# A change to a kernel

A Trainium2 kernel in raw Bass for eight cores. Each change is traced through the code before it is run; then its result is given, and at the end why.

## The inputs

From the reference program:

~~~python
D_MODEL = 2048
BATCH = 8
SEQ = 4096
DEPTH = 1
DEC_BATCH = 16
DEC_SEQ = 2048
MIX_WIDTH = D_MODEL
HEAD_DIM = 128
ATTN_WIDTH = MIX_WIDTH // 2
N_HEADS = ATTN_WIDTH // HEAD_DIM
N_KV = 2
GROUP = N_HEADS // N_KV
KV_WIDTH = N_KV * HEAD_DIM
WINDOW = 128
BLOCK = 128
ROPE_THETA = 10000.0
GMLP_WIDTH = MIX_WIDTH - ATTN_WIDTH
GMLP_HEAD_DIM = 128
N_GMLP_HEADS = GMLP_WIDTH // GMLP_HEAD_DIM
CHUNK = 128
PLE_DIM = 256
EPS = 1e-6
IN_SPLITS = (
    ATTN_WIDTH,
    ATTN_WIDTH + KV_WIDTH,
    ATTN_WIDTH + 2 * KV_WIDTH,
    2 * ATTN_WIDTH + 2 * KV_WIDTH,
    2 * ATTN_WIDTH + 2 * KV_WIDTH + GMLP_WIDTH,
    2 * ATTN_WIDTH + 2 * KV_WIDTH + 2 * GMLP_WIDTH,
)
IN_WIDTH = 2 * ATTN_WIDTH + 2 * KV_WIDTH + 3 * GMLP_WIDTH
def setup_inputs(seed: int = 0) -> dict:
    key = jax.random.key(seed)
    ks = jax.random.split(key, 16)
    f = jnp.float32
    nrm = jax.random.normal
    return {
        "x_prompt": nrm(ks[0], (BATCH, SEQ, D_MODEL), f),
        "x_sample": nrm(ks[1], (DEC_BATCH, DEC_SEQ, D_MODEL), f),
        "p_prompt": nrm(ks[2], (DEPTH, BATCH, SEQ, PLE_DIM), f),
        "p_sample": nrm(ks[3], (DEPTH, DEC_BATCH, DEC_SEQ, PLE_DIM), f),
        "pre_norm_g": 1.0 + 0.05 * nrm(ks[4], (DEPTH, D_MODEL), f),
        "w_in": nrm(ks[5], (DEPTH, D_MODEL, IN_WIDTH), f) * D_MODEL ** -0.5,
        "attn_sink": 0.5 * nrm(ks[6], (DEPTH, N_HEADS), f),
        "gmlp_ln_g": 1.0 + 0.05 * nrm(ks[7], (DEPTH, GMLP_WIDTH), f),
        "gmlp_ln_b": 0.02 * nrm(ks[8], (DEPTH, GMLP_WIDTH), f),
        "gmlp_ws": nrm(ks[9], (DEPTH, N_GMLP_HEADS, CHUNK, CHUNK), f) * CHUNK ** -0.5,
        "gmlp_bs": 1.0 + 0.05 * nrm(ks[10], (DEPTH, N_GMLP_HEADS, CHUNK), f),
        "w_out": nrm(ks[11], (DEPTH, MIX_WIDTH, D_MODEL), f) * MIX_WIDTH ** -0.5,
        "post_norm_g": 1.0 + 0.05 * nrm(ks[12], (DEPTH, D_MODEL), f),
        "w_pe": nrm(ks[13], (DEPTH, PLE_DIM, D_MODEL), f) * PLE_DIM ** -0.5,
        "w_pg": nrm(ks[14], (DEPTH, D_MODEL, D_MODEL), f) * D_MODEL ** -0.5,
    }
~~~

## The kernel

This version passes the check below. Parts that the changes do not touch are left out, as marked.

~~~python
import math
from contextlib import ExitStack
import numpy as np
import concourse.bass as bass
import concourse.mybir as mybir
from concourse.bass_utils import run_bass_kernel_spmd
F32 = mybir.dt.float32
BF16 = mybir.dt.bfloat16
AF = mybir.ActivationFunctionType
ALU = mybir.AluOpType
AX = mybir.AxisListType
D = 2048
INW = 5632
NB = 4
EPS = 1e-6
SCALE = 128.0 ** -0.5
WIN_ORDER = [2, 0, 1, 7, 8, 3, 4, 5, 6, 9, 10]
class Gate:
    def __init__(self, eng):
        self.eng = eng
        self.passed = {}
    def wait_ge(self, sem, value):
        if value > self.passed.get(sem.name, 0):
            self.passed[sem.name] = value
            self.eng.wait_ge(sem, value)
def build(seqs, rows_a, rows_b):
    nc = bass.Bass("TRN2", target_bir_lowering=False)
    def din(name, shape):
        return nc.dram_tensor(name, shape, F32, kind="ExternalInput").ap()
    xin = {"a": din("xa", [rows_a, D]), "b": din("xb", [rows_b, D])}
    pin = {"a": din("pa", [rows_a, 256]), "b": din("pb", [rows_b, 256])}
    yout = {"a": nc.dram_tensor("ya", [rows_a, D], F32, kind="ExternalOutput").ap(),
            "b": nc.dram_tensor("yb", [rows_b, D], F32, kind="ExternalOutput").ap()}
# ... lines 34 to 45 left out
    win_s = nc.dram_tensor("win_s", [11, 128, 8192], BF16).ap()
    wout_s = nc.dram_tensor("wout_s", [4, 128, 8192], BF16).ap()
    wpg_s = nc.dram_tensor("wpg_s", [4, 128, 8192], BF16).ap()
    wpe_s = nc.dram_tensor("wpe_s", [4, 128, 1024], BF16).ap()
    with ExitStack() as st:
        st.enter_context(nc.allow_non_contiguous_dma(reason="tiny per-partition parameter loads"))
        def sb(name, shape, dt):
            return st.enter_context(nc.sbuf_tensor("sb_" + name, shape, dt))
        def sem(name):
            return st.enter_context(nc.semaphore(name))
# ... lines 56 to 83 left out
        PT = PTt[:, :].rearrange("p (u j c) -> p u j c", u=2, j=3)
# ... lines 85 to 101 left out
        mf = sb("mf", [128, 128], F32)
        mhalf = sb("mhalf", [128, 4], F32)
        esink = sb("esink", [128, 8], F32)
        lng = sb("lng", [128, 8], F32)
        lnb = sb("lnb", [128, 8], F32)
        stt = sb("stt", [128, 64], F32)
        wr = sb("wr", [128, 2, 8192], BF16)
        wpe = sb("wpe", [128, 2, 1024], BF16)
        psum = [st.enter_context(nc.psum_tensor("ps%d" % i, [128, 512], F32)) for i in range(8)]
        psb = [p[:, :].bitcast(BF16) for p in psum]
        bs_bc = tmpA[:, :, :].rearrange("p s c -> p (s c)")
        wsf = sg[:, :, :].rearrange("p s (h q) -> p (s h) q", h=4)
        wsb = qr[:, :, :].rearrange("p s (h q) -> p (s h) q", h=4)
        C_SSQX, C_RX = 0, 6
        C_GSUM, C_GSSQ, C_GMEAN, C_GMSQ, C_GR = 12, 20, 24, 28, 32
        C_YSSQ, C_YT, C_YR = 36, 52, 56
        def col(c):
            return stt[:, c:c + 1]
        w_in_v = w_in.rearrange("(kc p) n -> p kc n", p=128)
        w_out_v = w_out.rearrange("(kc p) n -> p kc n", p=128)
        w_pg_v = w_pg.rearrange("(kc p) n -> p kc n", p=128)
        w_pe_v = w_pe.rearrange("(kc p) n -> p kc n", p=128)
        bank_full = [sem("bank_full%d" % i) for i in range(8)]
        bank_taken = [sem("bank_taken%d" % i) for i in range(8)]
        setup_in = sem("setup_in")
        pool_setup = sem("pool_setup")
        act_setup = sem("act_setup")
        dve_setup = sem("dve_setup")
        wr_kept = [sem("wr_kept%d" % i) for i in range(2)]
        wpe_kept = [sem("wpe_kept%d" % i) for i in range(2)]
        wr_cast = [sem("wr_cast%d" % i) for i in range(2)]
        wpe_cast = [sem("wpe_cast%d" % i) for i in range(2)]
        wr_in = [sem("wr_in%d" % i) for i in range(2)]
        wpe_in = [sem("wpe_in%d" % i) for i in range(2)]
        xh_in = [sem("xh_in%d" % i) for i in range(2)]
        xr_in = [sem("xr_in%d" % i) for i in range(4)]
        cs_in = sem("cs_in")
        pf_in = sem("pf_in")
        out_done = [sem("out_done%d" % i) for i in range(4)]
        x_ssq = sem("x_ssq")
        x_var = sem("x_var")
        x_sd = sem("x_sd")
        x_rms = sem("x_rms")
        hb_done = sem("hb_done")
        qr_done = sem("qr_done")
        masked = sem("masked")
        gv_ssq = sem("gv_ssq")
        g_var = sem("g_var")
        g_sd = sem("g_sd")
        g_rstd = sem("g_rstd")
        nn_done = sem("nn_done")
        gg_done = sem("gg_done")
        am_att = sem("am_att")
        am_sp = sem("am_sp")
        y_var = sem("y_var")
        y_sd = sem("y_sd")
        x1_done = sem("x1_done")
        x1b_done = sem("x1b_done")
        p_cast = sem("p_cast")
        y_out = sem("y_out")
        dve_step = sem("dve_step")
        tiles = []
        for (which, row0, nblk) in seqs:
            for b0 in range(0, nblk, NB):
                hl = 1 if b0 > 0 else 0
                hr = 1 if b0 + NB < nblk else 0
                tiles.append(dict(which=which, row0=row0, b0=b0, hl=hl, hr=hr, nkv=NB + hl + hr))
        NT = len(tiles)
        KV0, ROPE0, MASK0 = [0], [0], [0]
        def near(T, ui):
            own = T["hl"] + ui % NB
            return own, [s for s in (own - 1, own, own + 1) if 0 <= s < T["nkv"]]
        for T in tiles:
            KV0.append(KV0[-1] + T["nkv"])
            ROPE0.append(ROPE0[-1] + T["nkv"] + 8)
            MASK0.append(MASK0[-1] + sum(len(near(T, ui)[1]) - 1 for ui in range(8)))
        def masks_up_to(t, ui):
            return MASK0[t] + sum(len(near(tiles[t], u)[1]) - 1 for u in range(ui + 1))
        def rope_slot(t, r):
            T = tiles[t]
            return r if r < T["nkv"] else T["hl"] + (r - T["nkv"]) % NB
        def rope_before(t, r):
            half = rope_slot(t, r) % 2
            n = ROPE0[t] + r - 1
            while n >= 0:
                u = max(i for i in range(NT) if ROPE0[i] <= n)
                if rope_slot(u, n - ROPE0[u]) % 2 == half:
                    return u, n - ROPE0[u]
                n -= 1
            return None
        def h_block(n):
            u = max(i for i in range(NT) if KV0[i] <= n)
            return u, n - KV0[u]
        def h_slots(t):
            done = {g: [] for g in range(17)}
            begun = {g: [] for g in range(17)}
            if t + 1 < NT:
                left, pend = list(range(tiles[t + 1]["nkv"])), []
                for g in range(0, 16, 2):
                    if len(pend) >= 2:
# ... lines 202 to 208 left out
        def rows(T, s):
            r0 = T["row0"] + (T["b0"] + s) * 128
            return slice(r0, r0 + 128)
        def piece_in(n):
            if n < NP:
                return wr_cast[n % 2], 16 * (n // 2 + 1)
            return wr_in[n % 2], 16 * (n // 2 + 1 - (10 if n % 2 == 0 else 9))
        def wpe_loaded(m):
            if m < 4:
                return wpe_cast[m % 2], 16 * (m // 2 + 1)
            return wpe_in[m % 2], 16 * (m // 2 - 1)
        PS = {}
        block = st.enter_context(nc.Block())
        def filled(g, key):
            bank, use = PS[key]
            g.wait_ge(bank_full[bank], use + 1)
            return bank
        def taken(g, key):
            bank, use = PS[key]
            g.wait_ge(bank_taken[bank], use + 1)
        PIECES = ["kv", "q0", "q1", "vg0", "vg1", "ga0", "ga1", "u0", "u1", "gg0", "gg1",
                  "w0", "w1", "w2", "w3", "pg0", "pg1", "pg2", "pg3"]
        NP = len(PIECES)
        def last_key(n):
            t, pi = divmod(n, NP)
            name = PIECES[pi]
            if name == "kv":
                return ("kv", t, tiles[t]["nkv"] - 1)
            if name[0] == "q":
                return ("q", t, int(name[1]), 3)
            if name[:2] == "vg":
                return ("vg", t, int(name[2]), 3)
            if name[0] == "w":
                return ("w", t, int(name[1]), 3)
            if name[:2] == "pg":
                return ("pga", t, int(name[2]), 3)
            return (name[:-1], t, 4 * int(name[-1]) + 3)
        @block.tensor
        def _(eng):
            g = Gate(eng)
            def take(key):
                n = len(PS)
                bank, use = n % 8, n // 8
                PS[key] = (bank, use)
                g.wait_ge(bank_taken[bank], use)
                return bank
            def weights(t, pi):
                n = t * NP + pi
                g.wait_ge(*piece_in(n))
                return n % 2
            def transposes(key, src, n, out_bank):
                for c in range(n):
                    ins = eng.transpose(out=psb[out_bank][:, c * 128:(c + 1) * 128], in_=src(c), identity=ident[:, :])
                ins.then_inc(bank_full[out_bank], 1)
            def h_transposes(t, s):
                i = (KV0[t] + s) % 2
                for half in range(2):
                    k = take(("h", t, s, half))
                    g.wait_ge(hb_done, KV0[t] + s + 1)
                    transposes(None, lambda c: hb[:, i, (half * 8 + c) * 128:(half * 8 + c + 1) * 128], 8, k)
            def rope_transposes(t, r, nh):
                k = take(("rt", t, r))
                g.wait_ge(qr_done, ROPE0[t] + r + 1)
                qs = rope_slot(t, r) % 2
                transposes(None, lambda h: qr[:, qs, h * 128:(h + 1) * 128], nh, k)
            def mm_tok(t, key, ws, slot):
                k = take(key)
                taken(g, ("h", t, slot, 0))
                taken(g, ("h", t, slot, 1))
                for kc in range(16):
                    ins = eng.matmul(psum[k][:, :], lhsT=hT[:, kc, slot * 128:(slot + 1) * 128],
                                     rhs=wr[:, ws, kc * 512:(kc + 1) * 512], start=(kc == 0), stop=(kc == 15))
                ins.then_inc(bank_full[k], 1)
            def mm_feat(t, key, ws, cg):
                k = take(key)
                c0 = tiles[t]["hl"] * 128
                for kc in range(16):
                    ins = eng.matmul(psum[k][:, :], lhsT=wr[:, ws, kc * 512 + cg * 128:kc * 512 + (cg + 1) * 128],
                                     rhs=hT[:, kc, c0:c0 + 512], start=(kc == 0), stop=(kc == 15))
                ins.then_inc(bank_full[k], 1)
            def att_qk(t, ui):
                T = tiles[t]
# ... lines 291 to 301 left out
            def att_pv(t, ui):
                T = tiles[t]
# ... lines 304 to 323 left out
            for half in range(2):
                k = take(("wsum", half))
                taken(g, "wsT")
                eng.matmul(psum[k][:, :], lhsT=ones[:, :],
                           rhs=wsT[:, 4 * half:4 * half + 4, :].rearrange("p h q -> p (h q)"),
                           start=True, stop=True).then_inc(bank_full[k], 1)
            for s in range(tiles[0]["nkv"]):
                h_transposes(0, s)
            for t, T in enumerate(tiles):
                nkv, hl = T["nkv"], T["hl"]
                ws = weights(t, 0)
# ... lines 335 to 338 left out
                for gr in range(2):
                    ws = weights(t, 1 + gr)
                    for b in range(NB):
                        mm_tok(t, ("q", t, gr, b), ws, hl + b)
                        r = nkv + 4 * gr + b
                        rope_transposes(t, r - 1, 2 if r == nkv else 4)
                for half in range(2):
                    ws = weights(t, 3 + half)
# ... lines 347 to 391 left out
                    for half in range(2):
                        k = take(("x", t, b, half))
                        g.wait_ge(x1b_done, 4 * t + b + 1)
                        transposes(None, lambda c: x1b[b % 2][:, (half * 8 + c) * 128:(half * 8 + c + 1) * 128], 8, k)
                done, begun = h_slots(t)
                for i in range(4):
                    ws = weights(t, 15 + i)
                    m = 4 * t + i
                    for b in range(NB):
                        k_a, k_b = take(("pga", t, i, b)), take(("pgb", t, i, b))
                        taken(g, ("x", t, b, 0))
                        taken(g, ("x", t, b, 1))
                        for kc in range(16):
                            ins = eng.matmul(psum[k_a][:, :], lhsT=x1T[:, kc, b * 128:(b + 1) * 128],
                                             rhs=wr[:, ws, kc * 512:(kc + 1) * 512], start=(kc == 0), stop=(kc == 15))
                        ins.then_inc(bank_full[k_a], 1)
                        g.wait_ge(*wpe_loaded(m))
                        taken(g, ("p", t))
                        for c in range(2):
                            ins = eng.matmul(psum[k_b][:, :], lhsT=pT[:, c, b * 128:(b + 1) * 128],
                                             rhs=wpe[:, m % 2, c * 512:(c + 1) * 512], start=(c == 0), stop=(c == 1))
                        ins.then_inc(bank_full[k_b], 1)
                        for s in done[4 * i + b]:
                            h_transposes(t + 1, s)
                for s in done[16]:
                    h_transposes(t + 1, s)
        @block.scalar
        def _(eng):
            g = Gate(eng)
            def out_of(key, ins):
                ins.then_inc(bank_taken[PS[key][0]], 1)
            def h_begin(t, s):
                n = KV0[t] + s
                i = n % 2
                g.wait_ge(xh_in[i], 16 * (n // 2 + 1))
                if n >= 2:
                    filled(g, ("h", *h_block(n - 2), 1))
                if t > 0:
                    g.wait_ge(x1_done, 4 * t)
                eng.activation(out=hb[:, i, :], in_=xh[:, i, :], func=AF.Square,
                               accum_out=col(C_SSQX + s)).then_inc(x_ssq, 1)
                g.wait_ge(x_var, n + 1)
                eng.sqrt(out=col(C_RX + s), in_=col(C_RX + s)).then_inc(x_sd, 1)
            def h_out(t, s):
                key = ("h", t, s, 0)
                k = filled(g, key)
                if t > 0:
                    g.wait_ge(x1_done, 4 * t)
                out_of(key, eng.copy(out=hT[:, 0:8, s * 128:(s + 1) * 128],
                                     in_=psb[k][:, :].rearrange("p (c t) -> p c t", c=8)))
            def rope_out(t, r):
                T = tiles[t]
                key = ("rt", t, r)
                k = filled(g, key)
                if r < T["nkv"]:
                    nh, dst = 2, kT[:, :, r * 128:(r + 1) * 128]
                else:
                    gr, b = divmod(r - T["nkv"], 4)
                    nh, dst = 4, qT[:, 4 * gr:4 * gr + 4, b * 128:(b + 1) * 128]
                out_of(key, eng.copy(out=dst, in_=psb[k][:, 0:nh * 128].rearrange("p (h t) -> p h t", h=nh)))
            def exps(t, ui):
                T = tiles[t]
                own, js = near(T, ui)
                if ui >= 2:
                    filled(g, ("d", t, ui - 2))
                elif t > 0:
                    filled(g, ("x", t - 1, 2, 1))
                for jj in range(len(js)):
                    key = ("qk", t, ui, jj)
                    k = filled(g, key)
                    out_of(key, eng.activation(out=PT[:, ui % 2, jj, :], in_=psum[k][:, :], func=AF.Exp, scale=SCALE))
            g.wait_ge(setup_in, 16 * N_SETUP)
            eng.activation(out=esink[:, :], in_=esink[:, :], func=AF.Exp).then_inc(act_setup, 1)
            k = filled(g, "wsT")
            out_of("wsT", eng.copy(out=wsT[:, :, :].rearrange("p h q -> p (h q)"), in_=psb[k][:, :]))
            for s in range(tiles[0]["nkv"]):
                h_begin(0, s)
                h_out(0, s)
            for t, T in enumerate(tiles):
                nkv = T["nkv"]
                if t > 0:
                    filled(g, ("x", t - 1, 3, 1))
                    filled(g, ("pgb", t - 1, 3, 3))
                for s in range(1, nkv):
                    rope_out(t, s - 1)
                for gr in range(2):
                    for b in range(NB):
                        rope_out(t, nkv + 4 * gr + b - 1)
                g.wait_ge(hb_done, KV0[t + 1])
                for half in range(2):
                    for b in range(NB):
                        key = ("vg", t, half, b)
                        k = filled(g, key)
                        out_of(key, eng.activation(out=gv[:, b, half * 512:(half + 1) * 512], in_=psum[k][:, :],
                                                   func=AF.Gelu, accum_out=col(C_GSUM + 2 * b + half)))
                        if half == 0 and b == 0:
                            rope_out(t, nkv + 7)
                        if half == 1:
                            taken(g, ("vg", t, 0, b))
                            taken(g, ("vg", t, 1, b))
                            eng.activation(out=junk[:, :], in_=gv[:, b, :], func=AF.Square,
                                           accum_out=col(C_GSSQ + b)).then_inc(gv_ssq, 1)
                g.wait_ge(g_var, t + 1)
                gr_ = stt[:, C_GR:C_GR + 4]
                eng.sqrt(out=gr_, in_=gr_).then_inc(g_sd, 1)
                hooks = {"ga0": [0, 1], "ga1": [2, 3], "u0": [4, 5], "u1": [6, 7], "gg0": [], "gg1": []}
                for pi in range(5, 11):
                    name = PIECES[pi]
                    qk = hooks[name]
                    for cg in range(4):
                        if cg == 2 and qk:
                            exps(t, qk[0])
                        h = 4 * int(name[-1]) + cg
                        key = (name[:-1], t, h)
                        k = filled(g, key)
                        if name[:-1] == "ga":
                            out_of(key, eng.activation(out=gaT[:, h, :], in_=psum[k][:, :], func=AF.Silu))
                        elif name[:-1] == "u":
                            out_of(key, eng.activation(out=uT[:, h, :], in_=psum[k][:, :], func=AF.Gelu))
                        else:
                            n = 8 * t + h
                            if n >= 2:
                                g.wait_ge(gg_done, n - 1)
                            out_of(key, eng.activation(out=sg[:, cg % 2, :], in_=psum[k][:, :], func=AF.Silu))
                    if qk:
                        exps(t, qk[1])
                for i in range(4):
                    for b in range(NB):
                        key = ("w", t, i, b)
                        if t > 0:
                            g.wait_ge(out_done[b], 16 * t)
                        k = filled(g, key)
                        eng.copy(out=ys[:, b, i * 512:(i + 1) * 512], in_=psum[k][:, :])
                        js = b % 2
                        if 4 * i + b >= 2:
                            taken(g, ("w", t, (4 * i + b - 2) // 4, (b - 2) % 4))
                        out_of(key, eng.activation(out=junk[:, js * 512:(js + 1) * 512], in_=psum[k][:, :],
                                                   func=AF.Square, accum_out=col(C_YSSQ + 4 * b + i)))
                key = ("p", t)
                k = filled(g, key)
                filled(g, ("qk", t, 7, len(near(T, 7)[1]) - 1))
                out_of(key, eng.copy(out=pT.rearrange("p c t -> p (c t)"), in_=psb[k][:, :]))
                def cast(b):
                    g.wait_ge(x1_done, 4 * t + b + 1)
                    if b >= 2:
                        filled(g, ("x", t, b - 2, 1))
                    else:
                        filled(g, ("d", t, 7))
                    eng.copy(out=x1b[b % 2], in_=ys[:, b, :]).then_inc(x1b_done, 1)
                g.wait_ge(am_sp, 8 * t + 8)
                cast(0)
                for b in range(NB):
                    if b + 1 < NB:
                        cast(b + 1)
                    for half in range(2):
                        key = ("x", t, b, half)
                        k = filled(g, key)
                        out_of(key, eng.copy(out=x1T[:, half * 8:half * 8 + 8, b * 128:(b + 1) * 128],
                                             in_=psb[k][:, :].rearrange("p (c t) -> p c t", c=8)))
                done, begun = h_slots(t)
                filled(g, ("sp", t, 3, 1))
                for i in range(4):
                    for b in range(NB):
                        n = 4 * i + b
                        key = ("pga", t, i, b)
                        k = filled(g, key)
                        if n >= 2:
                            taken(g, ("pgb", t, (n - 2) // 4, (n - 2) % 4))
                        out_of(key, eng.activation(out=sig[:, n % 2, :], in_=psum[k][:, :], func=AF.Sigmoid))
                        for s in done[n]:
                            h_out(t + 1, s)
                        for s in begun[n]:
                            h_begin(t + 1, s)
                for s in done[16]:
                    h_out(t + 1, s)
        @block.vector
        def _(eng):
            g = Gate(eng)
            steps = [0]
            def out_of(key, ins):
                ins.then_inc(bank_taken[PS[key][0]], 1)
            def step(ins):
                ins.then_inc(dve_step, 1)
                steps[0] += 1
            def after_step():
                g.wait_ge(dve_step, steps[0])
            def h_begin(t, s):
                n = KV0[t] + s
                g.wait_ge(x_ssq, n + 1)
                eng.tensor_scalar(out=col(C_RX + s), in0=col(C_SSQX + s), scalar1=1.0 / D, scalar2=EPS,
                                  op0=ALU.mult, op1=ALU.add).then_inc(x_var, 1)
                g.wait_ge(x_sd, n + 1)
                eng.reciprocal(out=col(C_RX + s), in_=col(C_RX + s)).then_inc(x_rms, 1)
                g.wait_ge(x_rms, n + 1)
                eng.scalar_tensor_tensor(out=hb[:, n % 2, :], in0=xh[:, n % 2, :], scalar=col(C_RX + s), in1=preg[:, :],
                                         op0=ALU.mult, op1=ALU.mult).then_inc(hb_done, 1)
            def h_out(t, s):
                key = ("h", t, s, 1)
                k = filled(g, key)
                out_of(key, eng.tensor_copy(out=hT[:, 8:16, s * 128:(s + 1) * 128],
                                            in_=psb[k][:, :].rearrange("p (c t) -> p c t", c=8)))
            def rope(t, r, key, nh, release):
                slot = rope_slot(t, r)
                w = nh * 128
                k = filled(g, key)
                psv = psum[k][:, 0:w].rearrange("p (h t d) -> p h t d", h=nh, t=2)
                av = ropeA[:, 0:w].rearrange("p (h t d) -> p h t d", h=nh, t=2)
                bv = ropeB[:, 0:w].rearrange("p (h t d) -> p h t d", h=nh, t=2)
                cosb = cs[:, slot, 0:64]
                sinb = cs[:, slot, 64:128]
                g.wait_ge(qr_done, ROPE0[t] + r)
                g.wait_ge(cs_in, 16 * (t + 1))
                eng.tensor_tensor(out=av, in0=psv, in1=cosb.unsqueeze(1).unsqueeze(1).to_broadcast([128, nh, 2, 64]),
                                  op=ALU.mult)
                eng.tensor_tensor(out=bv[:, :, 0, :], in0=psv[:, :, 1, :],
                                  in1=sinb.unsqueeze(1).to_broadcast([128, nh, 64]), op=ALU.mult)
                ins = eng.tensor_tensor(out=bv[:, :, 1, :], in0=psv[:, :, 0, :],
                                        in1=sinb.unsqueeze(1).to_broadcast([128, nh, 64]), op=ALU.mult)
                if release:
                    out_of(key, ins)
                return k
            def att_out(t, ui):
                gr, n = ui // NB, ui % NB
                rs = ui % 2
                key = ("d", t, ui)
                k_d = filled(g, key)
                for h in range(4):
                    ins = eng.tensor_scalar(out=Rr[:, rs, h * 128:(h + 1) * 128], in0=psum[k_d][:, h * 128:(h + 1) * 128],
                                            scalar1=esink[:, 4 * gr + h:4 * gr + h + 1], scalar2=None, op0=ALU.add)
                out_of(key, ins)
                taken(g, key)
                step(eng.reciprocal(out=Rr[:, rs, :], in_=Rr[:, rs, :]))
                key = ("o", t, ui)
                k_o = filled(g, key)
                after_step()
# ... lines 627 to 634 left out
            eng.tensor_copy(out=wsb, in_=wsf).then_inc(dve_setup, 1)
            for half in range(2):
                key = ("wsum", half)
                k = filled(g, key)
                for h4 in range(4):
                    h = 4 * half + h4
                    ins = eng.scalar_tensor_tensor(out=Bias[:, h, :], in0=psum[k][:, h4 * 128:(h4 + 1) * 128],
                                                   scalar=lnb[:, h:h + 1], in1=bs_bc[:, h * 128:(h + 1) * 128],
                                                   op0=ALU.mult, op1=ALU.add)
                out_of(key, ins)
            g.wait_ge(act_setup, 1)
            for s in range(tiles[0]["nkv"]):
                h_begin(0, s)
                h_out(0, s)
            for t, T in enumerate(tiles):
                nkv = T["nkv"]
                if t > 0:
                    filled(g, ("x", t - 1, 3, 1))
                for s in range(nkv):
                    key = ("kv", t, s)
                    k = rope(t, s, key, 2, False)
                    out_of(key, eng.tensor_copy(out=vv[:, s, :], in_=psum[k][:, 256:512]))
                for gr in range(2):
                    for b in range(NB):
                        rope(t, nkv + 4 * gr + b, ("q", t, gr, b), 4, True)
                gs = stt[:, C_GSUM:C_GSUM + 8].rearrange("p (b t) -> p b t", t=2)
                mean = stt[:, C_GMEAN:C_GMEAN + 4]
                msq = stt[:, C_GMSQ:C_GMSQ + 4]
                gr_ = stt[:, C_GR:C_GR + 4]
                gssq = stt[:, C_GSSQ:C_GSSQ + 4]
                g.wait_ge(gv_ssq, 4 * t + 4)
                step(eng.tensor_tensor(out=mean, in0=gs[:, :, 0], in1=gs[:, :, 1], op=ALU.add))
                after_step()
                step(eng.tensor_scalar(out=mean, in0=mean, scalar1=1.0 / 1024, scalar2=None, op0=ALU.mult))
                after_step()
                step(eng.tensor_tensor(out=msq, in0=mean, in1=mean, op=ALU.mult))
                after_step()
                step(eng.scalar_tensor_tensor(out=gr_, in0=gssq, scalar=1.0 / 1024, in1=msq, op0=ALU.mult, op1=ALU.subtract))
                after_step()
                eng.tensor_scalar(out=gr_, in0=gr_, scalar1=EPS, scalar2=None, op0=ALU.add).then_inc(g_var, 1)
                g.wait_ge(g_sd, t + 1)
                eng.reciprocal(out=gr_, in_=gr_).then_inc(g_rstd, 1)
                g.wait_ge(g_rstd, t + 1)
                for b in range(NB):
                    eng.tensor_scalar(out=nn[:, b, :], in0=gv[:, b, :], scalar1=stt[:, C_GMEAN + b:C_GMEAN + b + 1],
                                      scalar2=stt[:, C_GR + b:C_GR + b + 1],
                                      op0=ALU.subtract, op1=ALU.mult).then_inc(nn_done, 1)
                hooks = {"ga0": [], "ga1": [0, 1], "u0": [2, 3], "u1": [4, 5], "gg0": [6, 7], "gg1": []}
                for pi in range(5, 11):
                    name = PIECES[pi]
                    pv = hooks[name]
                    for cg in range(4):
                        if cg in (1, 3) and len(pv) > cg // 2:
                            att_out(t, pv[cg // 2])
                        if name[:-1] == "gg":
                            h = 4 * int(name[-1]) + cg
                            taken(g, ("u", t, h))
                            taken(g, ("gg", t, h))
                            eng.tensor_tensor(out=uT[:, h, :], in0=uT[:, h, :], in1=sg[:, cg % 2, :],
                                              op=ALU.mult).then_inc(gg_done, 1)
                for b in range(NB):
                    for hq in range(2):
                        key = ("sp", t, b, hq)
                        rs = hq
                        k = filled(g, key)
                        for h in range(4):
                            hh = 4 * hq + h
                            ins = eng.scalar_tensor_tensor(out=tmpA[:, rs, h * 128:(h + 1) * 128],
                                                           in0=psum[k][:, h * 128:(h + 1) * 128], scalar=lng[:, hh:hh + 1],
                                                           in1=Bias[:, hh, :], op0=ALU.mult, op1=ALU.add)
                        out_of(key, ins)
                        taken(g, key)
                        g.wait_ge(gg_done, 8 * t + 4 * hq + 4)
                        eng.tensor_tensor(out=amT[:, 8 + 4 * hq:8 + 4 * hq + 4, b * 128:(b + 1) * 128],
                                          in0=tmpA[:, rs, :].rearrange("p (h q) -> p h q", h=4),
                                          in1=uT[:, 4 * hq:4 * hq + 4, b * 128:(b + 1) * 128],
                                          op=ALU.mult).then_inc(am_sp, 1)
                yt = stt[:, C_YT:C_YT + 4]
                yr = stt[:, C_YR:C_YR + 4]
                taken(g, ("w", t, 3, 3))
                step(eng.reduce_sum(out=yt, in_=stt[:, C_YSSQ:C_YSSQ + 16].rearrange("p (b i) -> p b i", i=4), axis=AX.X))
                after_step()
                eng.tensor_scalar(out=yr, in0=yt, scalar1=1.0 / D, scalar2=EPS, op0=ALU.mult, op1=ALU.add).then_inc(y_var, 1)
                g.wait_ge(y_sd, t + 1)
                for b in range(NB):
                    step(eng.scalar_tensor_tensor(out=ys[:, b, :], in0=ys[:, b, :], scalar=col(C_YR + b), in1=postg[:, :],
                                                  op0=ALU.mult, op1=ALU.mult))
                    g.wait_ge(xr_in[b], 16 * (t + 1))
# ... lines 723 to 732 left out
                                                      op=ALU.mult))
                        taken(g, key)
                        g.wait_ge(x1b_done, 4 * t + 4)
                        eng.tensor_tensor(out=ys[:, b, i * 512:(i + 1) * 512], in0=ys[:, b, i * 512:(i + 1) * 512],
                                          in1=tmp2[:, n % 2, :], op=ALU.add).then_inc(y_out, 1)
                        for s in done[n]:
                            h_out(t + 1, s)
                        for s in begun[n]:
                            h_begin(t + 1, s)
                for s in done[16]:
                    h_out(t + 1, s)
        @block.gpsimd
        def _(eng):
            g = Gate(eng)
            n_setup = [0]
            def setup(ins):
                ins.then_inc(pool_setup, 1)
                n_setup[0] += 1
                g.wait_ge(pool_setup, n_setup[0])
            for (dst, sign, cmp) in ((ident, -1, ALU.is_equal), (maskP, -1, ALU.is_ge), (maskN, 1, ALU.is_ge)):
                setup(eng.memset(mf[:, :], 1.0))
                setup(eng.affine_select(out=mf[:, :], in_=mf[:, :], pattern=[[sign, 128]], compare_op=cmp,
                                        fill=0.0, base=0, channel_multiplier=-sign))
                setup(eng.tensor_copy(out=dst[:, :], in_=mf[:, :]))
            setup(eng.memset(ones[:, :], 1.0))
            setup(eng.memset(mhalf[:, :], -0.5))
            def rope_add(t, r, key, nh):
                w = nh * 128
                qs = rope_slot(t, r) % 2
                av = ropeA[:, 0:w].rearrange("p (h t d) -> p h t d", h=nh, t=2)
                bv = ropeB[:, 0:w].rearrange("p (h t d) -> p h t d", h=nh, t=2)
                qv = qr[:, qs, 0:w].rearrange("p (h t d) -> p h t d", h=nh, t=2)
                before = rope_before(t, r)
                if before is not None:
                    filled(g, ("rt", *before))
                else:
                    filled(g, "wsT")
                taken(g, key)
                eng.tensor_tensor(out=qv[:, :, 0, :], in0=av[:, :, 0, :], in1=bv[:, :, 0, :], op=ALU.subtract)
                eng.tensor_tensor(out=qv[:, :, 1, :], in0=av[:, :, 1, :], in1=bv[:, :, 1, :],
                                  op=ALU.add).then_inc(qr_done, 1)
            def cast_in(n):
                if n >= 2:
                    filled(g, last_key(n - 2))
                    g.wait_ge(wr_kept[n % 2], 16 * (n // 2))
                if n < 11:
                    src = w_in_v[:, :, WIN_ORDER[n] * 512:(WIN_ORDER[n] + 1) * 512]
                elif n < 15:
                    src = w_out_v[:, :, (n - 11) * 512:(n - 10) * 512]
                else:
                    src = w_pg_v[:, :, (n - 15) * 512:(n - 14) * 512]
                eng.dma_start(out=wr[:, n % 2, :].rearrange("p (k c) -> p k c", k=16), in_=src).then_inc(wr_cast[n % 2], 16)
            def cast_in_pe(m):
                if m >= 2:
                    filled(g, ("pgb", 0, m - 2, 3))
                    g.wait_ge(wpe_kept[m % 2], 16 * (m // 2))
                eng.dma_start(out=wpe[:, m % 2, :].rearrange("p (k c) -> p k c", k=2),
                              in_=w_pe_v[:, :, m * 512:(m + 1) * 512]).then_inc(wpe_cast[m % 2], 16)
            cast_in(0)
            for t, T in enumerate(tiles):
                if t == 0:
                    cast_in(1)
                for s in range(T["nkv"]):
                    rope_add(t, s, ("kv", t, s), 2)
                for gr in range(2):
                    if t == 0:
                        cast_in(2 + gr)
                    for b in range(NB):
                        rope_add(t, T["nkv"] + 4 * gr + b, ("q", t, gr, b), 4)
                if t == 0:
                    for n in range(4, 7):
                        cast_in(n)
                for ui in range(8):
                    if t == 0 and ui in (2, 4, 6):
                        cast_in(6 + ui // 2)
                    own, js = near(T, ui)
                    for jj, s in enumerate(js):
                        if s != own:
                            m = maskP if s < own else maskN
                            taken(g, ("qk", t, ui, jj))
                            pv = PT[:, ui % 2, jj, :].rearrange("p (h q) -> p h q", h=4)
                            eng.tensor_tensor(out=pv, in0=pv, in1=m[:, :].unsqueeze(1).to_broadcast([128, 4, 128]),
                                              op=ALU.mult).then_inc(masked, 1)
                if t == 0:
                    for n in range(10, 16):
                        cast_in(n)
                    cast_in_pe(0)
                    cast_in_pe(1)
                g.wait_ge(pf_in, 16 * (t + 1))
                eng.tensor_copy(out=pbb, in_=pf).then_inc(p_cast, 1)
                g.wait_ge(y_var, t + 1)
                yr = stt[:, C_YR:C_YR + 4]
                eng.tensor_tensor(out=yr, in0=yr, in1=mhalf[:, :], op=ALU.pow).then_inc(y_sd, 1)
                if t == 0:
                    cast_in(16)
                    for i in range(1, 4):
                        if 16 + i < NP:
                            cast_in(16 + i)
                        if i + 1 < 4:
                            cast_in_pe(i + 1)
        @block.sync
        def _(eng):
            g = Gate(eng)
            def load_cs(t):
                T = tiles[t]
                pos0 = (T["b0"] - T["hl"]) * 128
                if t > 0:
                    taken(g, ("q", t - 1, 1, 3))
                eng.dma_start(out=cs[:, 0:T["nkv"], :],
                              in_=cs_d[pos0:pos0 + T["nkv"] * 128, :].rearrange("(s p) c -> p s c", p=128)).then_inc(cs_in, 16)
            def load_xh(t, s):
                T = tiles[t]
                n = KV0[t] + s
                if t > 0:
                    filled(g, ("w", t - 1, 3, 3))
                if n >= 2:
                    g.wait_ge(hb_done, n - 1)
                eng.dma_start(out=xh[:, n % 2, :], in_=xin[T["which"]][rows(T, s - T["hl"]), :]).then_inc(xh_in[n % 2], 16)
            def load_piece(n):
                t, pi = divmod(n, NP)
                if pi < 11:
                    src = win_s[WIN_ORDER[pi], :, :]
                else:
                    src = wout_s[pi - 11, :, :] if pi < 15 else wpg_s[pi - 15, :, :]
                filled(g, last_key(n - 2))
                g.wait_ge(wr_kept[0], 16 * 10)
                g.wait_ge(wr_kept[1], 16 * 9)
                eng.dma_start(out=wr[:, n % 2, :], in_=src).then_inc(wr_in[n % 2], 16)
            def keep_piece(n):
                if n < 11:
                    dst = win_s[WIN_ORDER[n], :, :]
                else:
                    dst = wout_s[n - 11, :, :] if n < 15 else wpg_s[n - 15, :, :]
                g.wait_ge(wr_cast[n % 2], 16 * (n // 2 + 1))
                eng.dma_start(out=dst, in_=wr[:, n % 2, :]).then_inc(wr_kept[n % 2], 16)
            def keep_wpe(m):
                g.wait_ge(wpe_cast[m % 2], 16 * (m // 2 + 1))
                eng.dma_start(out=wpe_s[m, :, :], in_=wpe[:, m % 2, :]).then_inc(wpe_kept[m % 2], 16)
            def load_wpe(t, i):
                m = 4 * t + i
                if m >= 2:
                    filled(g, ("pgb", (m - 2) // 4, (m - 2) % 4, 3))
                g.wait_ge(wpe_kept[0], 32)
                g.wait_ge(wpe_kept[1], 32)
                eng.dma_start(out=wpe[:, m % 2, :], in_=wpe_s[i, :, :]).then_inc(wpe_in[m % 2], 16)
# ... lines 878 to 886 left out
            load_cs(0)
            for s in range(tiles[0]["nkv"]):
                load_xh(0, s)
            for t, T in enumerate(tiles):
                for pi, name in enumerate(PIECES):
                    n = t * NP + pi
                    if t == 0:
                        keep_piece(n)
                        if pi >= 15:
                            keep_wpe(pi - 15)
                    if n + 1 >= NP and n + 1 < NT * NP:
                        load_piece(n + 1)
                    if name == "w0":
# ... lines 900 to 923 left out
            for b in range(NB):
                g.wait_ge(out_done[b], 16 * NT)
    return nc
N_SETUP = 21
def _cs_table():
    inv = 1.0 / (10000.0 ** (np.arange(0, 128, 2, dtype=np.float32) / np.float32(128)))
    ang = np.arange(4096, dtype=np.float32)[:, None] * inv[None, :].astype(np.float32)
    return np.concatenate([np.cos(ang), np.sin(ang)], axis=1).astype(np.float32)
_NC_CACHE = {}
def _weights_map(pre_norm_g, w_in, attn_sink, gmlp_ln_g, gmlp_ln_b, gmlp_ws, gmlp_bs, w_out, post_norm_g, w_pe, w_pg):
    c = np.ascontiguousarray
    return {
        "w_in": c(w_in[0]), "w_out": c(w_out[0]), "w_pg": c(w_pg[0]), "w_pe": c(w_pe[0]),
        "pre_g": c(pre_norm_g[0:1]), "post_g": c(post_norm_g[0:1]), "sink": c(attn_sink[0:1]),
        "ln_g": c(gmlp_ln_g[0:1]), "ln_b": c(gmlp_ln_b[0:1]), "ws": c(gmlp_ws[0]),
        "bs": c(gmlp_bs[0].reshape(1, 1024)), "cs": _cs_table(),
    }
# ... lines 941 to 965 left out
~~~

## The check

Each version is built for the chip and then run in the instruction-level simulator with its race detector on. The run must end, and the outputs must be finite and agree with the reference within bounds. A version can fail by a data race, a semaphore race, a deadlock, NaN or inf, wrong values, a read of memory that it has not written, or a refusal by the build. The simulator fills memory that was never written with NaN and refuses most reads of bytes that still belong to an earlier tile.

## Change 1, to the kernel above

~~~diff
--- before.py
+++ after.py
@@ -141,14 +141,12 @@
         x_ssq = sem("x_ssq")
         x_var = sem("x_var")
         x_sd = sem("x_sd")
-        x_rms = sem("x_rms")
         hb_done = sem("hb_done")
         qr_done = sem("qr_done")
         masked = sem("masked")
         gv_ssq = sem("gv_ssq")
         g_var = sem("g_var")
         g_sd = sem("g_sd")
-        g_rstd = sem("g_rstd")
         nn_done = sem("nn_done")
         gg_done = sem("gg_done")
         am_att = sem("am_att")
@@ -430,8 +428,6 @@
                     g.wait_ge(x1_done, 4 * t)
                 eng.activation(out=hb[:, i, :], in_=xh[:, i, :], func=AF.Square,
                                accum_out=col(C_SSQX + s)).then_inc(x_ssq, 1)
-                g.wait_ge(x_var, n + 1)
-                eng.sqrt(out=col(C_RX + s), in_=col(C_RX + s)).then_inc(x_sd, 1)
             def h_out(t, s):
                 key = ("h", t, s, 0)
                 k = filled(g, key)
@@ -491,9 +487,6 @@
                             taken(g, ("vg", t, 1, b))
                             eng.activation(out=junk[:, :], in_=gv[:, b, :], func=AF.Square,
                                            accum_out=col(C_GSSQ + b)).then_inc(gv_ssq, 1)
-                g.wait_ge(g_var, t + 1)
-                gr_ = stt[:, C_GR:C_GR + 4]
-                eng.sqrt(out=gr_, in_=gr_).then_inc(g_sd, 1)
                 hooks = {"ga0": [0, 1], "ga1": [2, 3], "u0": [4, 5], "u1": [6, 7], "gg0": [], "gg1": []}
                 for pi in range(5, 11):
                     name = PIECES[pi]
@@ -581,8 +574,6 @@
                 eng.tensor_scalar(out=col(C_RX + s), in0=col(C_SSQX + s), scalar1=1.0 / D, scalar2=EPS,
                                   op0=ALU.mult, op1=ALU.add).then_inc(x_var, 1)
                 g.wait_ge(x_sd, n + 1)
-                eng.reciprocal(out=col(C_RX + s), in_=col(C_RX + s)).then_inc(x_rms, 1)
-                g.wait_ge(x_rms, n + 1)
                 eng.scalar_tensor_tensor(out=hb[:, n % 2, :], in0=xh[:, n % 2, :], scalar=col(C_RX + s), in1=preg[:, :],
                                          op0=ALU.mult, op1=ALU.mult).then_inc(hb_done, 1)
             def h_out(t, s):
@@ -673,8 +664,6 @@
                 after_step()
                 eng.tensor_scalar(out=gr_, in0=gr_, scalar1=EPS, scalar2=None, op0=ALU.add).then_inc(g_var, 1)
                 g.wait_ge(g_sd, t + 1)
-                eng.reciprocal(out=gr_, in_=gr_).then_inc(g_rstd, 1)
-                g.wait_ge(g_rstd, t + 1)
                 for b in range(NB):
                     eng.tensor_scalar(out=nn[:, b, :], in0=gv[:, b, :], scalar1=stt[:, C_GMEAN + b:C_GMEAN + b + 1],
                                       scalar2=stt[:, C_GR + b:C_GR + b + 1],
@@ -771,6 +760,10 @@
                 eng.tensor_tensor(out=qv[:, :, 0, :], in0=av[:, :, 0, :], in1=bv[:, :, 0, :], op=ALU.subtract)
                 eng.tensor_tensor(out=qv[:, :, 1, :], in0=av[:, :, 1, :], in1=bv[:, :, 1, :],
                                   op=ALU.add).then_inc(qr_done, 1)
+            def h_rms(t, s):
+                n = KV0[t] + s
+                g.wait_ge(x_var, n + 1)
+                eng.tensor_tensor(out=col(C_RX + s), in0=col(C_RX + s), in1=mhalf[:, 0:1], op=ALU.pow).then_inc(x_sd, 1)
             def cast_in(n):
                 if n >= 2:
                     filled(g, last_key(n - 2))
@@ -789,6 +782,8 @@
                 eng.dma_start(out=wpe[:, m % 2, :].rearrange("p (k c) -> p k c", k=2),
                               in_=w_pe_v[:, :, m * 512:(m + 1) * 512]).then_inc(wpe_cast[m % 2], 16)
             cast_in(0)
+            for s in range(tiles[0]["nkv"]):
+                h_rms(0, s)
             for t, T in enumerate(tiles):
                 if t == 0:
                     cast_in(1)
@@ -802,6 +797,9 @@
                 if t == 0:
                     for n in range(4, 7):
                         cast_in(n)
+                g.wait_ge(g_var, t + 1)
+                gr_ = stt[:, C_GR:C_GR + 4]
+                eng.tensor_tensor(out=gr_, in0=gr_, in1=mhalf[:, :], op=ALU.pow).then_inc(g_sd, 1)
                 for ui in range(8):
                     if t == 0 and ui in (2, 4, 6):
                         cast_in(6 + ui // 2)
@@ -830,6 +828,9 @@
                             cast_in(16 + i)
                         if i + 1 < 4:
                             cast_in_pe(i + 1)
+                if t + 1 < NT:
+                    for s in range(tiles[t + 1]["nkv"]):
+                        h_rms(t + 1, s)
         @block.sync
         def _(eng):
             g = Gate(eng)
~~~

### Trace

1. The hunks, in order.
   - Semaphores `x_rms` and `g_rstd` are removed.
   - ScalarE `h_begin` loses its wait on `x_var` and the sqrt into `col(C_RX + s)`.
   - ScalarE loses the wait on `g_var` and the sqrt into `C_GR`.
   - VectorE `h_begin` loses the reciprocal and the `x_rms` wait. It still waits `x_sd`.
   - VectorE loses the `C_GR` reciprocal and the `g_rstd` wait. It still waits `g_sd`.
   - GpSimd gains `h_rms`, which waits `x_var`, does a pow with `mhalf[:, 0:1]` and increments `x_sd`.
   - GpSimd calls `h_rms(0, s)` for every slot after `cast_in(0)`.
   - GpSimd gains the `C_GR` pow, between `wait_ge(g_var, t + 1)` and the `g_sd` increment, after the rope adds.
   - GpSimd calls `h_rms(t + 1, s)` at the end of each tile, after the `cast_in(16)` block.

2. Legality and values. `pow` with in1 from `mhalf` stands in the old code for `yr`, on [128, 4] fp32 SBUF. The new operands are [128, 1] and [128, 4] fp32 columns of `stt`, also SBUF, so no PSUM is touched. `mhalf` is filled by `setup(eng.memset(mhalf[:, :], -0.5))`, and `setup` waits on `pool_setup` after each instruction, so the bytes are written first. The base is a mean square plus EPS, or a variance plus EPS, and its power -0.5 equals the reciprocal of the square root.

3. Do removed waits expose the `hb` or `C_RX` bytes? ScalarE writes Square into `hb[:, i, :]` and increments `x_ssq`. VectorE waits `x_ssq` n + 1, writes `C_RX` and increments `x_var`. GpSimd waits that, then increments `x_sd`, and VectorE then writes `hb`. Every link is a semaphore attached to the producer. For n = 0, 1, 2 the values are 1, 2, 3 on each. `x_sd` has one incrementing engine, GpSimd, so no count is shared. This closes for both memory and semaphores.

4. Tile 0 start: can GpSimd stand in `h_rms(0, s)` for ever? It needs `x_var`, which needs `x_ssq`, which needs `xh_in`, loaded by sync before its tile loop. For n >= 2 ScalarE also waits `filled(g, ("h", *h_block(n - 2), 1))`, a transpose that follows `hb_done`, which the previous `h_rms` allows. The setup work precedes the loop. `cast_in(1)` now follows all these, but piece 1 is used only for q0. No cycle here.

5. The `C_GR` pow on GpSimd. For t = 0 it follows `cast_in(4)`, `cast_in(5)` and `cast_in(6)`. `cast_in(6)` waits `last_key(4)`, the last vg1 matmul, which needs piece 4, already cast. `g_var` needs `gv_ssq`, which needs vg work and the k and q ropes, whose `rope_add` calls lie earlier on GpSimd. Pieces 5 and 6 are cast already, and `cast_in(7)` is after the pow, so nothing the pow awaits depends on a later GpSimd instruction. VectorE then reads `C_GR` after `g_sd`. The place is sound.

6. The tile boundary. `h_rms(1, s)` follows, in GpSimd program order for t = 0, `cast_in(16)`, then i = 1: `cast_in(17)`, `cast_in_pe(2)`; i = 2: `cast_in(18)`, `cast_in_pe(3)`; i = 3: 16 + 3 = 19 is not below NP = 19 and 4 is not below 4, so nothing. The `filled` waits on this path after `cast_in(16)` are `cast_in(17)`: `last_key(15)` = ("pga", 0, 0, 3); `cast_in_pe(2)`: ("pgb", 0, 0, 3); `cast_in(18)`: `last_key(16)` = ("pga", 0, 1, 3); `cast_in_pe(3)`: ("pgb", 0, 1, 3). With n = 4 * i + b, the last two are slot n = 7. So `x_sd` for tile 1's first block cannot rise until TensorE has finished slot 7 of the pg pieces.

7. Who needs `x_sd` before that? VectorE runs, inside the pg loop, `for s in begun[n]: h_begin(t + 1, s)`, and that function holds VectorE at `g.wait_ge(x_sd, n + 1)`. `h_slots` is partly left out. Its printed part is `left, pend = list(range(tiles[t + 1]["nkv"])), []` and `for g in range(0, 16, 2)` with a test on `len(pend) >= 2`. It starts at g = 0 with `pend` empty, which points to the first block beginning at slot 0. In the tensor engine `done` lists transposes only; there is no `begun[16]` loop on ScalarE or VectorE, so all beginnings fall within slots 0 to 14.

8. Can TensorE reach slot 7 while VectorE stands in `begun[0]`? VectorE has taken ("pgb", 0, 0, 0) and nothing later. Each slot takes two banks by `n % 8`, so four slots fill all eight banks. Slots 1, 2, 3 and 4 can be filled: slot 4 reuses slot 0's two banks, which ScalarE and VectorE have released. Slot 5 reuses slot 1's banks, and its `take(("pgb", 0, 1, 1))` waits `bank_taken` for ("pgb", 0, 0, 1), which only VectorE gives. ScalarE does not help: its sigmoids take pga banks, and it also waits `taken(g, ("pgb", ...))` two slots back. TensorE stops at slot 5.

9. The loop of waits then closes. GpSimd passes `cast_in(17)` and `cast_in_pe(2)`, since slot 3 is filled, and stops in `cast_in(18)` on slot 7. Slot 7 waits for VectorE's release of slot 1. VectorE waits for `x_sd`, which comes from `h_rms(1, 0)`, behind `cast_in(18)` in GpSimd's program order. If the first beginning were slot 2, TensorE would reach slot 6, which is still short of 7; only a first beginning at slot 3 or later (4, on even slots) would escape. In the old kernel the square root was on ScalarE, which makes its own `h_begin` in the same slot, so GpSimd's casts were not in this chain.

10. Later tiles. For t >= 1 the `cast_in` block is skipped, so GpSimd reaches `h_rms(t + 1, s)` straight after the `y_sd` pow. That path has no such cycle, but tile 0 comes first. With a second tile the stop does not depend on timing.

11. Weighing. Memory order and semaphore counts hold, and the pow is legal. The fault met first is a cycle in tile 0 between GpSimd's `cast_in(18)`, TensorE's bank wait and VectorE's `x_sd` wait. It would hold on every schedule, given a first beginning in slot 0 or 2 as the printed loop indicates. The forecast is a deadlock; the remaining doubt is the left-out part of `h_slots`.

Verdict before the run: it deadlocks (chance of passing: 5 in 100).

### Result

The version deadlocked.

~~~text
DeadlockException: Deadlock detected!
simulate(): machine quiescent with 5 timeline(s) still parked — deadlock:
  Core 0: DVE waits for PL, PL waits for PE, PE waits for DVE.
  Core 0: DVE is stuck at I-34849 (EventSemaphore, just before kernel.py:577): x_sd (Sem146) is 5 and must be >= 6. PL I-41146 (TensorTensor, kernel.py:766) would add 1, but comes 7 instructions after I-41139, where PL is stuck; 84 more instructions would add to it.
  Core 0: PL is stuck at I-41139 (EventSemaphore, just before kernel.py:777): bank_full0 (Sem100) is 19 and must be >= 21. PE I-1631 (Matmult, kernel.py:259) would add 1, but comes 8 instructions after I-1623, where PE is stuck; 330 more instructions would add to it.
  Core 0: PE is stuck at I-1623 (EventSemaphore, just before kernel.py:259): hb_done (Sem147) is 5 and must be >= 6. DVE I-34850 (TensorScalarPtr, kernel.py:577) would add 1, but comes 1 instruction after I-34849, where DVE is stuck; 84 more instructions would add to it.
  Core 0: SP is stuck at I-42767 (EventSemaphore, just before kernel.py:851): hb_done (Sem147) is 5 and must be >= 6. DVE I-34850 (TensorScalarPtr, kernel.py:577) would add 1, but comes 1 instruction after I-34849, where DVE is stuck; 84 more instructions would add to it.
  Core 0: ACT is stuck at I-29510 (EventSemaphore, just before kernel.py:553): bank_taken1 (Sem109) is 18 and must be >= 19. DVE I-34853 (TensorTensor, kernel.py:721) would add 1, but comes 4 instructions after I-34849, where DVE is stuck; 331 more instructions would add to it.
~~~

## Trying a fix

Steps 6 to 9 found this cycle: PL is in `cast_in(18)` at `bank_full0` 19 of 21, ahead of the sixth `x_sd`. Only PE's stop differs: `hb_done` 5 of 6 in `h_transposes(1, 0)`. `h_rms` must follow `begun` between casts.

~~~diff
--- before.py
+++ after.py
@@ -824,12 +824,14 @@
                 if t == 0:
                     cast_in(16)
-                    for i in range(1, 4):
+                done, begun = h_slots(t)
+                for i in range(4):
+                    if t == 0 and i > 0:
                         if 16 + i < NP:
                             cast_in(16 + i)
                         if i + 1 < 4:
                             cast_in_pe(i + 1)
-                if t + 1 < NT:
-                    for s in range(tiles[t + 1]["nkv"]):
-                        h_rms(t + 1, s)
+                    for b in range(NB):
+                        for s in begun[4 * i + b]:
+                            h_rms(t + 1, s)
         @block.sync
         def _(eng):
~~~

The roots begun in slots 0 to 3 now precede `cast_in(17)`, those of slots 4 to 7 precede `cast_in(18)`, and later ones follow it. Each cast still comes before the slots that need its piece, and every `x_sd` count keeps its order. The risks are the left-out sync order of `load_xh` and keeps, and a buffer shared in left-out lines that ScalarE's removed `g_var` wait may have protected. Both look small. Chance of passing: 84 in 100.

The patched version passed the check.

The run confirms that the cycle is gone and no second fault shows; nothing ran on a chip. The patch cures the fault by placing each `h_rms` by `begun`, and keeps the roots on GpSimd. It adds an order: `cast_in(17)` and `cast_in(18)` now also wait for the `x_var` of blocks begun in earlier slots. That `begun` lists the blocks in the order that the `x_sd` counts need rests on `h_slots`, which is partly left out. The shared buffers in left-out lines remain unseen, but the check found no fault there.

## Why change 1 failed

An in-order queue runs nothing behind a wait that is still unmet, so a root must not stand behind a cast whose wait needs matmuls that cannot run until that root is used.

In the passing kernel ScalarE made the square root in its own `h_begin`, in the slot where the block begins, so no cast stood in the chain.

The cycle is in the program's own waits. The Trainium skill, "Debugging Trainium Hangs", names unsatisfiable semaphore waits as a cause of hangs, so a chip would hang too (not run).

The trace in hindsight. Steps 6 and 7 decided it: the casts ahead of `h_rms` and VectorE's hold at `x_sd`.

Step 8 is false where it says "TensorE stops at slot 5". It stops after slot 4, in tile 1's first transposes, at `hb_done`. Its "Slot 5 reuses slot 1's banks" is also wrong: those transposes come first and take slot 1's banks.

Step 9's "Slot 7 waits for VectorE's release of slot 1" holds through the second half of those transposes, which takes slot 1's second bank; the wait that stops TensorE first is `hb_done`. Step 11's "TensorE's bank wait" is wrong for the same reason.

Step 7's first beginning at slot 0 rested on the partly left-out `h_slots`. The bank counts agree with it: ScalarE was waiting for slot 1's release, so VectorE stood after slot 0.

To carry over. When a step in a cross-engine chain moves to another in-order queue, check every wait already ahead of it there, and whether any of those waits needs work that lies downstream of the moved step.
